# A change to a kernel

A Trainium2 kernel in Tile. Each change is traced through the code before it is run; then its result is given, and at the end why.

## The inputs

From the reference program:

~~~python
D_MODEL = 1024
BATCH = 1
SEQ = 1024
DEPTH = 2
CTX_LEN = 256
GRID_W = 64
LRU_WIDTH = 512
LRU_HEADS = 8
LRU_BLOCK = LRU_WIDTH // LRU_HEADS
CONV_W = 4
LRU_C = 8.0
DA_HEADS = 4
DA_HEAD_DIM = 64
DA_V_DIM = 2 * DA_HEAD_DIM
DA_WIDTH = DA_HEADS * DA_V_DIM
Q_BLOCK = 128
ROPE_BASE = 10000.0
IN_EVEN = 2 * LRU_WIDTH + 3 * DA_WIDTH
IN_SPLITS = (LRU_WIDTH, 2 * LRU_WIDTH, 2 * LRU_WIDTH + DA_WIDTH, 2 * LRU_WIDTH + 2 * DA_WIDTH)
FNET_GROUPS = 4
FNET_GROUP_DIM = D_MODEL // FNET_GROUPS
N_GROUPS = 4
EXPERTS_PER_GROUP = 8
N_EXPERTS = N_GROUPS * EXPERTS_PER_GROUP
TOP_K = 2
EXPERT_FF = 512
MOE_BLOCK = 128
LN_EPS = 1e-6
ALPHA = (2.0 * DEPTH) ** 0.25
BETA = (8.0 * DEPTH) ** -0.25
kernel_name = "hybrid_rglru_diffattn_fnet_hmoe_dit"
_first_inputs = setup_inputs
_narrow_inputs = setup_inputs
~~~

The reference program's inputs, by name, type and shape:

~~~text
x: float32 [1, 1024, 1024]
c: float32 [1, 1024]
ctx: float32 [1, 256, 1024]
c_ctx: float32 [1024]
ada_w: float32 [2, 1024, 6144]
ada_b: float32 [2, 6144]
ln_g: float32 [2, 2, 1024]
ln_b: float32 [2, 2, 1024]
ev_w_in: float32 [1, 1024, 2560]
ev_conv_w: float32 [1, 4, 512]
ev_conv_b: float32 [1, 512]
ev_gate_a_w: float32 [1, 2, 8, 64, 64]
ev_gate_a_b: float32 [1, 2, 512]
ev_gate_x_w: float32 [1, 2, 8, 64, 64]
ev_gate_x_b: float32 [1, 2, 512]
ev_lru_lambda: float32 [1, 2, 512]
ev_da_lambda: float32 [1, 4, 64]
ev_da_subln: float32 [1, 128]
ev_w_out: float32 [1, 1024, 1024]
od_w_out: float32 [1, 1024, 1024]
od_b_out: float32 [1, 1024]
moe_wg: float32 [2, 1024, 4]
moe_bg: float32 [2, 4]
moe_wf: float32 [2, 1024, 32]
moe_bf: float32 [2, 32]
moe_w1: float32 [2, 32, 1024, 512]
moe_w3: float32 [2, 32, 1024, 512]
moe_w2: float32 [2, 32, 512, 1024]
~~~

## The kernel

This version passes the check below. Parts that the changes do not touch are left out, as marked.

~~~python
import math
from contextlib import ExitStack
import numpy as np
import concourse.bass as bass
import concourse.tile as tile
from concourse import mybir
from concourse.masks import make_identity
F32 = mybir.dt.float32
F16 = mybir.dt.float16
BF16 = mybir.dt.bfloat16
I32 = mybir.dt.int32
AF = mybir.ActivationFunctionType
OP = mybir.AluOpType
AX = mybir.AxisListType
PSUM = bass.MemoryType.PSUM
DRAM = bass.MemoryType.DRAM
D = 1024
SEQ = 1024
CTX = 256
NT = SEQ // 128
NKC = D // 128
DEPTH = 2
LRU_W = 512
HEADS = 4
HD = 64
FF = 512
NE = 32
NG = 4
EPG = 8
GRID_W = 64
EPS = 1e-6
ALPHA = (2.0 * DEPTH) ** 0.25
WS = 256.0
XS = 16.0
UN = 1.0 / (WS * XS)
PS_SC = 4096.0
class K:
    def __init__(self, ctx, tc, io):
        nc = tc.nc
        self.tc, self.nc, self.io = tc, nc, io
        self.const = ctx.enter_context(tc.tile_pool(name="const", bufs=1))
        self.dram = ctx.enter_context(tc.tile_pool(name="dram", bufs=1, space=DRAM))
        self.vec = ctx.enter_context(tc.tile_pool(name="vec", bufs=1))
        self.small = ctx.enter_context(tc.tile_pool(name="small", bufs=4))
        c = self.const
        self.id16 = c.tile([128, 128], F16, name="id16")
        make_identity(nc, self.id16)
        self.id32 = c.tile([128, 128], F32, name="id32")
        make_identity(nc, self.id32)
        self.xs = c.tile([128, NT, D], F32, name="xs")
        self.ada = self.dram.tile([DEPTH, 2, 6 * D], F32, name="ada")
        self.trow = self.dram.tile([SEQ, 2 * D], F16, name="trow")
        self.ybuf = self.dram.tile([2 * SEQ, D], F32, name="ybuf")
        self.logit = c.tile([128, NT, NG + NE], F32, name="logit")
    def bcast(self, t, ap, width):
        self.nc.sync.dma_start(t, bass.AP(tensor=ap.tensor, offset=ap.offset, ap=[[0, 128], [1, width]]))
    def split(self, hi, lo, src, scale):
        self.nc.scalar.activation(hi, src, AF.Copy, scale=scale)
        self.nc.vector.scalar_tensor_tensor(lo, src, scale, hi, op0=OP.mult, op1=OP.subtract)
    def rsqrt(self, out, v, n, tag):
        nc = self.nc
        t = self.small.tile([128, n], F32, name="rsq_t_" + tag)
        y = out
        yi = out.bitcast(I32)
        nc.vector.tensor_scalar(yi, v.bitcast(I32), 1, None, op0=OP.logical_shift_right)
        nc.vector.tensor_scalar(yi, yi, -1.0, float(0x5F3759DF), op0=OP.mult, op1=OP.add)
        for _ in range(4):
            nc.vector.tensor_tensor(t, y, y, op=OP.mult)
            nc.vector.tensor_tensor(t, t, v, op=OP.mult)
            nc.vector.tensor_scalar(t, t, -0.5, 1.5, op0=OP.mult, op1=OP.add)
            nc.vector.tensor_tensor(y, y, t, op=OP.mult)
    def stats(self, src, tag):
        nc = self.nc
        st = self.small.tile([128, 2, 6], F32, name="st_" + tag)
        for i in range(2):
            nc.vector.bn_stats(st[:, i, :], src[:, i * 512:(i + 1) * 512])
        mv = self.small.tile([128, 2], F32, name="mv_" + tag)
        nc.vector.bn_aggr(mv, st)
        v = self.small.tile([128, 1], F32, name="ve_" + tag)
        nc.vector.tensor_scalar(v, mv[:, 1:2], EPS, None, op0=OP.add)
        r = self.small.tile([128, 1], F32, name="rs_" + tag)
        self.rsqrt(r, v, 1, tag)
        return mv[:, 0:1], r
    def norm_affine(self, out, src, mul, add, tag):
        nc = self.nc
        mean, r = self.stats(src, tag)
        nc.vector.scalar_tensor_tensor(out, src, mean, mul, op0=OP.subtract, op1=OP.mult)
        nc.vector.scalar_tensor_tensor(out, out, r, add, op0=OP.mult, op1=OP.add)
class PostMix:
    def __init__(self, k, l, ctx, ysc):
        nc, tc, io = k.nc, k.tc, k.io
        self.k, self.l = k, l
        self.wk = ctx.enter_context(tc.tile_pool(name=f"pm{l}", bufs=2))
        c1 = ctx.enter_context(tc.tile_pool(name=f"pmc{l}", bufs=1))
        self.ps = ctx.enter_context(tc.tile_pool(name=f"pmp{l}", bufs=2, space=PSUM))
        v = {}
        for name, i in (("g1", 2), ("sh2", 3), ("sc2", 4)):
            v[name] = c1.tile([128, D], F32, name=name)
            k.bcast(v[name], k.ada[l, 0, i * D:(i + 1) * D], D)
        nc.vector.tensor_scalar(v["g1"], v["g1"], ysc, None, op0=OP.mult)
        for name in ("ln_g", "ln_b"):
            v[name] = c1.tile([128, D], F32, name=name)
            k.bcast(v[name], io[name][l, 0], D)
        self.v = v
        wr = c1.tile([128, NKC, NG + NE], F32, name="wr")
        nc.sync.dma_start(wr[:, :, :NG], io["moe_wg"][l].rearrange("(c p) n -> p c n", p=128))
        nc.sync.dma_start(wr[:, :, NG:], io["moe_wf"][l].rearrange("(c p) n -> p c n", p=128))
        self.wrh = c1.tile([128, NKC, NG + NE], F16, name="wrh")
        self.wrl = c1.tile([128, NKC, NG + NE], F16, name="wrl")
        k.split(self.wrh, self.wrl, wr, WS)
        self.br = c1.tile([128, NG + NE], F32, name="br")
        k.bcast(self.br[:, :NG], io["moe_bg"][l], NG)
        k.bcast(self.br[:, NG:], io["moe_bf"][l], NE)
    def tile_(self, j, y):
        k, nc, v = self.k, self.k.nc, self.v
        x = k.xs[:, j]
        z = self.wk.tile([128, D], F32, name="z")
# ... lines 118 to 122 left out
        t = self.wk.tile([128, D], F32, name="t")
        k.norm_affine(t, x, v["sc2"], v["sh2"], "b")
        thl = self.wk.tile([128, 2, D], F16, name="thl")
        k.split(thl[:, 0], thl[:, 1], t, XS)
        nc.sync.dma_start(k.trow[j * 128:(j + 1) * 128, :], thl.rearrange("p a d -> p (a d)"))
        tT = []
        for a in range(2):
            p = self.ps.tile([128, NKC, 128], F16, name="tp")
            for c in range(NKC):
                nc.tensor.transpose(p[:, c, :], thl[:, a, c * 128:(c + 1) * 128], k.id16)
            s = self.wk.tile([128, NKC, 128], F16, name=f"tT{a}")
            if a:
                nc.vector.tensor_copy(s, p)
            else:
                nc.scalar.activation(s, p, AF.Copy)
            tT.append(s)
        pl = self.ps.tile([128, NG + NE], F32, name="pl", bufs=1)
        for i, (a, w) in enumerate(((0, self.wrh), (0, self.wrl), (1, self.wrh))):
# ... lines 141 to 144 left out
def routing(k, l, ctx, pool):
    nc, tc = k.nc, k.tc
    wk = ctx.enter_context(tc.tile_pool(name=f"rt{l}", bufs=1))
    ps = ctx.enter_context(tc.tile_pool(name=f"rtp{l}", bufs=1, space=PSUM))
    BIG = 1.0e30
    def T(shape, name, dt=F32):
        return wk.tile(shape, dt, name=name)
    g = k.logit[:, :, :NG]
    f = k.logit[:, :, NG:]
    tt, ts, stt = nc.vector.tensor_tensor, nc.vector.tensor_scalar, nc.vector.scalar_tensor_tensor
    def iota(n, name, base=0, mult=0, pattern=None):
        t = T([128, n], name)
        nc.gpsimd.iota(t, pattern=pattern or [[1, n]], base=base, channel_multiplier=mult,
                       allow_small_or_imprecise_dtypes=True)
        return t
    io32 = iota(NE, "io32")
    io128 = iota(128, "io128")
    io256 = iota(256, "io256")
    tok1 = iota(NT * 2, "tok1", base=1, mult=2, pattern=[[256, NT], [1, 2]])
    def first_max(src, n, mx, tag):
        nc.vector.tensor_reduce(mx, src, axis=AX.X, op=OP.max)
        eq = T([128, NT, n], "eq" + tag)
        tt(eq, src, mx[:, :, None].to_broadcast([128, NT, n]), op=OP.is_equal)
        key = T([128, NT, n], "key" + tag)
        ts(key, eq, -1024.0, 1024.0, op0=OP.mult, op1=OP.add)
        tt(key, key, io32[:, None, :n].to_broadcast([128, NT, n]), op=OP.add)
        ix = T([128, NT], "ix" + tag)
        nc.vector.tensor_reduce(ix, key, axis=AX.X, op=OP.min)
        tt(eq, io32[:, None, :n].to_broadcast([128, NT, n]), ix[:, :, None].to_broadcast([128, NT, n]),
           op=OP.is_equal)
        return eq
    gm = T([128, NT], "gm")
    gsel = first_max(g, NG, gm, "g")
# ... lines 178 to 189 left out
    E = T([128, NT, 2, NE], "E")
    v1, v2 = T([128, NT], "v1"), T([128, NT], "v2")
    e0 = first_max(fm, NE, v1, "0")
    nc.vector.tensor_copy(E[:, :, 0, :], e0)
    stt(fm, e0, -4.0 * BIG, fm, op0=OP.mult, op1=OP.add)
    e1 = first_max(fm, NE, v2, "1")
    nc.vector.tensor_copy(E[:, :, 1, :], e1)
    gate = pool.tile([128, NT, 2], F32, name="gate")
# ... lines 198 to 203 left out
    tt(gate[:, :, 1], gate[:, :, 0], ex, op=OP.mult)
    cb = T([128, NT, NE], "cb", BF16)
    tt(cb, e0, e1, op=OP.add)
    tri = T([128, 128], "tri", BF16)
# ... lines 208 to 212 left out
    pr = ps.tile([128, NT, NE], F32, name="pr")
    pt = ps.tile([128, NT, NE], F32, name="pt")
    nc.tensor.matmul(pr.rearrange("p t e -> p (t e)"), tri, cb.rearrange("p t e -> p (t e)"), start=True, stop=True)
    nc.tensor.matmul(pt.rearrange("p t e -> p (t e)"), ones, cb.rearrange("p t e -> p (t e)"), start=True, stop=True)
    tot = T([128, NT, NE], "tot")
    nc.vector.tensor_copy(tot, pt)
    pre = T([128, NT + 1, NE], "pre")
    nc.vector.memset(pre[:, 0, :], 0.0)
    for j in range(NT):
        tt(pre[:, j + 1, :], pre[:, j, :], tot[:, j, :], op=OP.add)
    cnt = pool.tile([128, NE], I32, name="cnt")
    nc.vector.tensor_copy(cnt, pre[:, NT, :])
    R = T([128, NT, NE], "R")
    tt(R, pr, pre[:, :NT, :], op=OP.add)
    RE = T([128, NT, 2, NE], "RE")
    tt(RE, E, R[:, :, None, :].to_broadcast([128, NT, 2, NE]), op=OP.mult)
    rank = T([128, NT, 2], "rank")
    nc.vector.tensor_reduce(rank, RE, axis=AX.X, op=OP.add)
    ei = T([128, NT, 2], "ei")
    tt(RE, E, io32[:, None, None, :].to_broadcast([128, NT, 2, NE]), op=OP.mult)
    nc.vector.tensor_reduce(ei, RE, axis=AX.X, op=OP.add)
    ri = T([128, NT, 2], "ri", I32)
# ... lines 235 to 237 left out
    ts(rlo, ri, 127, None, op0=OP.bitwise_and)
    col, rl = T([128, NT, 2], "col"), T([128, NT, 2], "rl")
    nc.vector.tensor_copy(col, rhi)
    stt(col, ei, 8.0, col, op0=OP.mult, op1=OP.add)
    nc.vector.tensor_copy(rl, rlo)
    tab = ps.tile([128, 256], F32, name="tab")
    for j in range(NT):
        for a in range(2):
            oh = wk.tile([128, 128], F16, name="oh", bufs=3)
            ts(oh, io128, rl[:, j, a:a + 1], None, op0=OP.is_equal)
            vv = wk.tile([128, 256], F16, name="vv", bufs=3)
            ts(vv, io256, col[:, j, a:a + 1], tok1[:, 2 * j + a:2 * j + a + 1], op0=OP.is_equal, op1=OP.mult)
            nc.tensor.matmul(tab, oh, vv, start=(j == 0 and a == 0), stop=(j == NT - 1 and a == 1))
    pair = pool.tile([128, 256], I32, name="pair")
    ts(pair, tab, -1.0, None, op0=OP.add)
    ptok = pool.tile([128, 256], I32, name="ptok")
    ts(ptok, pair, 1, None, op0=OP.logical_shift_right)
    return gate, pair, ptok, cnt
def moe(k, l, ctx):
    nc, tc, io = k.nc, k.tc, k.io
    keep = ctx.enter_context(tc.tile_pool(name=f"mk{l}", bufs=1))
# ... lines 259 to 261 left out
    with ExitStack() as ectx:
        raw = ectx.enter_context(tc.tile_pool(name=f"raw{l}", bufs=3))
        wp = ectx.enter_context(tc.tile_pool(name=f"wp{l}", bufs=10))
        wk = ectx.enter_context(tc.tile_pool(name=f"ex{l}", bufs=2))
        ps = ectx.enter_context(tc.tile_pool(name=f"exp{l}", bufs=1, space=PSUM))
        NB = 3
        xg = [keep.tile([128, 2 * D], F16, name=f"xg{i}") for i in range(NB)]
        for t in xg:
            nc.gpsimd.memset(t, 0.0)
        w1, w3, w2 = io["moe_w1"][l], io["moe_w3"][l], io["moe_w2"][l]
        state = {"n": 0}
        def load(e):
            W = {}
            for name, src in (("1", w1[e]), ("3", w3[e]), ("2", w2[e])):
                n = src.shape[1]
                nch = 2048 // n
                for half in range(2):
                    r = raw.tile([128, nch, n], F32, name="raw", tag="raw")
                    rows = src[half * nch * 128:(half + 1) * nch * 128]
                    nc.sync.dma_start(r, rows.rearrange("(c p) n -> p c n", p=128))
                    h = wp.tile([128, nch, n], F16, name="wh", tag="wh")
                    lo = wp.tile([128, nch, n], F16, name="wl", tag="wl")
                    k.split(h, lo, r, WS)
                    for c in range(nch):
                        W[name, half * nch + c] = (h[:, c, :], lo[:, c, :])
            return W
        def block(e, b, W):
            col = e * 8 + b
            g = xg[state["n"] % NB]
            state["n"] += 1
            nc.gpsimd.indirect_dma_start(
                out=g, out_offset=None, in_=k.trow,
                in_offset=bass.IndirectOffsetOnAxis(ap=ptok[:, col:col + 1], axis=0),
                bounds_check=SEQ - 1, oob_is_err=False)
            xT = []
            for a in range(2):
                p = ps.tile([128, NKC, 128], F16, name="px", tag="px", bufs=2)
                for c in range(NKC):
                    nc.tensor.transpose(p[:, c, :], g[:, a * D + c * 128:a * D + (c + 1) * 128], k.id16)
                s = wk.tile([128, NKC, 128], F16, name=f"xT{a}")
                if a:
                    nc.vector.tensor_copy(s, p)
                else:
                    nc.scalar.activation(s, p, AF.Copy)
                xT.append(s)
            h1 = ps.tile([128, FF], F32, name="h1")
            h3 = ps.tile([128, FF], F32, name="h3")
            for hp, w in ((h1, "1"), (h3, "3")):
                for c in range(NKC):
                    wh, wl = W[w, c]
                    nc.tensor.matmul(hp, xT[0][:, c, :], wh, start=(c == 0), stop=False)
                    nc.tensor.matmul(hp, xT[0][:, c, :], wl, start=False, stop=False)
                    nc.tensor.matmul(hp, xT[1][:, c, :], wh, start=False, stop=(c == NKC - 1))
            s1 = wk.tile([128, FF], F32, name="s1")
            nc.scalar.activation(s1, h1, AF.Silu, scale=UN)
            gs = wk.tile([128, FF], F32, name="gs")
            nc.vector.scalar_tensor_tensor(gs, h3, UN * XS, s1, op0=OP.mult, op1=OP.mult)
            gh = wk.tile([128, FF], F16, name="gh")
            gl = wk.tile([128, FF], F16, name="gl")
            nc.scalar.activation(gh, gs, AF.Copy)
            nc.vector.tensor_tensor(gl, gs, gh, op=OP.subtract)
            p = ps.tile([128, 2, FF // 128, 128], F16, name="pg")
            for a, t in ((0, gh), (1, gl)):
                for c in range(FF // 128):
                    nc.tensor.transpose(p[:, a, c, :], t[:, c * 128:(c + 1) * 128], k.id16)
            gT = wk.tile([128, 2, FF // 128, 128], F16, name="gT")
            nc.vector.tensor_copy(gT, p)
            y = wk.tile([128, D], F32, name="y")
            for n in range(2):
                py = ps.tile([128, 512], F32, name="py", tag="py", bufs=2)
                for c in range(FF // 128):
                    wh, wl = W["2", c]
                    s = slice(n * 512, (n + 1) * 512)
                    nc.tensor.matmul(py, gT[:, 0, c, :], wh[:, s], start=(c == 0), stop=False)
                    nc.tensor.matmul(py, gT[:, 0, c, :], wl[:, s], start=False, stop=False)
                    nc.tensor.matmul(py, gT[:, 1, c, :], wh[:, s], start=False, stop=(c == FF // 128 - 1))
                nc.scalar.activation(y[:, s], py, AF.Copy, scale=UN)
            nc.gpsimd.indirect_dma_start(
                out=k.ybuf, out_offset=bass.IndirectOffsetOnAxis(ap=pair[:, col:col + 1], axis=0),
                in_=y, in_offset=None, bounds_check=2 * SEQ - 1, oob_is_err=False)
        def more(e, b, W, c):
            if b < 8:
                with tc.If(c > b * 128):
                    block(e, b, W)
                    more(e, b + 1, W, c)
        for e in range(NE):
            W = load(e)
            block(e, 0, W)
            c = nc.values_load(cnt[0:1, e:e + 1], min_val=0, max_val=SEQ)
            more(e, 1, W, c)
    with ExitStack() as cctx:
        v1 = cctx.enter_context(tc.tile_pool(name=f"cv{l}", bufs=1))
        wk = cctx.enter_context(tc.tile_pool(name=f"cb{l}", bufs=3))
        v = {}
        v["g2"] = v1.tile([128, D], F32, name="g2")
        k.bcast(v["g2"], k.ada[l, 0, 5 * D:6 * D], D)
        for name in ("ln_g", "ln_b"):
            v[name] = v1.tile([128, D], F32, name=name)
            k.bcast(v[name], io[name][l, 1], D)
        yr = k.ybuf.rearrange("(j p a) d -> j p (a d)", p=128, a=2)
        for j in range(NT):
            y = wk.tile([128, 2, D], F32, name="yc")
            nc.sync.dma_start(y.rearrange("p a d -> p (a d)"), yr[j])
            m = wk.tile([128, D], F32, name="m")
            nc.scalar.activation(m, y[:, 0], AF.Copy, scale=gate[:, j, 0:1])
            nc.vector.scalar_tensor_tensor(m, y[:, 1], gate[:, j, 1:2], m, op0=OP.mult, op1=OP.add)
            nc.gpsimd.tensor_tensor(m, m, v["g2"], op=OP.mult)
# ... lines 369 to 371 left out
def fourier_tables():
    n = np.arange(SEQ // 2, dtype=np.int64)[:, None]
    def parts(a, s):
        a = a * s
        hi = a.astype(np.float16)
        return hi, (a - hi.astype(np.float64)).astype(np.float16)
    def ang(k, per):
        return 2.0 * np.pi * ((n[:per // 2 if per == SEQ else per] * k[None, :]) % per) / per
    ke, ko = np.arange(0, SEQ // 2, 2), np.arange(1, SEQ // 2, 2)
    te = np.concatenate([np.cos(ang(ke, SEQ)), np.sin(ang(ke, SEQ))], axis=1)
# ... lines 382 to 386 left out
    for name, t in (("te", te), ("to", to), ("cd", np.cos(a)), ("sd", np.sin(a))):
        out[name + "_h"], out[name + "_l"] = parts(t, WS)
    return out
def fnet(k, l, ctx):
    nc, tc, io = k.nc, k.tc, k.io
    GD = 256
    yp = ctx.enter_context(tc.tile_pool(name="fy", bufs=1))
    YH = yp.tile([128, NKC, SEQ], F16, name="YH")
    YL = yp.tile([128, NKC, SEQ], F16, name="YL")
    pm = None
    with ExitStack() as fctx:
        c1 = fctx.enter_context(tc.tile_pool(name="fc", bufs=1))
        AH = c1.tile([128, NKC, 512], F16, name="AH")
        AL = c1.tile([128, NKC, 512], F16, name="AL")
        BH = c1.tile([128, NKC, 512], F16, name="BH")
        BL = c1.tile([128, NKC, 512], F16, name="BL")
        NH = c1.tile([128, NKC], F16, name="NH")
        NL = c1.tile([128, NKC], F16, name="NL")
        tab = {}
        for name in ("te", "to", "cd", "sd"):
            for a in ("_h", "_l"):
                ap = io[name + a]
                t = c1.tile([128, ap.shape[0] // 128, ap.shape[1]], F16, name=name + a)
                nc.sync.dma_start(t, ap.rearrange("(c p) n -> p c n", p=128))
                tab[name + a] = t
        with ExitStack() as hctx:
            c2 = hctx.enter_context(tc.tile_pool(name="fh", bufs=1))
            wk = hctx.enter_context(tc.tile_pool(name="fw", bufs=2))
            ps = hctx.enter_context(tc.tile_pool(name="fp", bufs=2, space=PSUM))
            sc = c2.tile([128, D], F32, name="sc1")
            sh = c2.tile([128, D], F32, name="sh1")
            k.bcast(sh, k.ada[l, 0, 0:D], D)
            k.bcast(sc, k.ada[l, 0, D:2 * D], D)
            UV = {}
            for u in "uv":
                for a in "hl":
                    UV[u, a] = c2.tile([128, NT // 2, D], F16, name=u + a)
            for j in range(NT // 2):
                h = []
                for i, jj in enumerate((j, j + NT // 2)):
                    t = wk.tile([128, D], F32, name=f"h{i}")
                    k.norm_affine(t, k.xs[:, jj], sc, sh, f"f{i}")
                    h.append(t)
                for u, op in (("u", OP.add), ("v", OP.subtract)):
                    t = wk.tile([128, D], F32, name="f" + u)
                    nc.gpsimd.tensor_tensor(t, h[0], h[1], op=op)
                    k.split(UV[u, "h"][:, j], UV[u, "l"][:, j], t, XS)
            s = UN / 32.0 * XS
            nc.vector.memset(BH[:, :, 0:1], 0.0)
            nc.vector.memset(BL[:, :, 0:1], 0.0)
            for dc in range(NKC):
                for u, tb, o in (("u", "te", 0), ("v", "to", 256)):
                    p = ps.tile([128, 512], F32, name="pf" + u)
                    for j in range(NT // 2):
# ... lines 441 to 444 left out
                        nc.tensor.matmul(p, UV[u, "l"][:, j, sl], tab[tb + "_h"][:, j], start=False, stop=last)
                    k.split(AH[:, dc, o:o + 256], AL[:, dc, o:o + 256], p[:, 0:256], s)
                    if u == "u":
                        k.split(NH[:, dc:dc + 1], NL[:, dc:dc + 1], p[:, 256:257], s)
                        k.split(BH[:, dc, 1:256], BL[:, dc, 1:256], p[:, 257:512], s)
                    else:
                        k.split(BH[:, dc, 256:512], BL[:, dc, 256:512], p[:, 256:512], s)
        with ExitStack() as dctx:
            wk = dctx.enter_context(tc.tile_pool(name="dw", bufs=2))
            ps = dctx.enter_context(tc.tile_pool(name="dp", bufs=2, space=PSUM))
            s = UN / 16.0
            def three(p, sth, stl, mh, ml, kc):
                nc.tensor.matmul(p, sth, mh, start=(kc == 0), stop=False)
                nc.tensor.matmul(p, stl, mh, start=False, stop=False)
                nc.tensor.matmul(p, sth, ml, start=False, stop=(kc == 1))
            for g in range(D // GD):
                for m in range(2):
                    P = ps.tile([128, 512], F32, name="P")
                    Q = ps.tile([128, 512], F32, name="Q")
                    N = ps.tile([128, 1], F32, name="N")
# ... lines 465 to 475 left out
                    qs = wk.tile([128, 512], F32, name="qs")
                    nc.scalar.activation(qs, Q, AF.Copy, scale=s)
                    y = wk.tile([128, SEQ], F32, name="y")
                    st = nc.vector.scalar_tensor_tensor
                    for o, src in ((0, slice(0, 256)), (1, slice(256, 512))):
                        st(y[:, o:512:2], P[:, src], s, qs[:, src], op0=OP.mult, op1=OP.subtract)
                    st(y[:, 1022:512:-2], P[:, 1:256], s, qs[:, 1:256], op0=OP.mult, op1=OP.add)
                    st(y[:, 1023:512:-2], P[:, 256:512], s, qs[:, 256:512], op0=OP.mult, op1=OP.add)
                    nc.vector.tensor_scalar(y[:, 512:513], N, s, None, op0=OP.mult)
                    dc = 2 * g + m
                    k.split(YH[:, dc], YL[:, dc], y, XS)
    with ExitStack() as octx:
        wr = octx.enter_context(tc.tile_pool(name="ow", bufs=2))
        wc = octx.enter_context(tc.tile_pool(name="owc", bufs=1))
        ps = octx.enter_context(tc.tile_pool(name="op", bufs=2, space=PSUM))
        WH, WL = load_split(k, wr, wc, io["od_w_out"][0], "od")
        pm = PostMix(k, l, octx, UN)
        gb = wc.tile([128, D], F32, name="gb")
# ... lines 494 to 498 left out
def load_split(k, wr, wc, src, name):
    H = wc.tile([128, NKC, D], F16, name=name + "H")
    L = wc.tile([128, NKC, D], F16, name=name + "L")
    for c in range(0, NKC, 2):
        r = wr.tile([128, 2, D], F32, name="raw")
        k.nc.sync.dma_start(r, src[c * 128:(c + 2) * 128].rearrange("(c p) n -> p c n", p=128))
        k.split(H[:, c:c + 2], L[:, c:c + 2], r, WS)
    return H, L
def out_proj(k, ps, YH, YL, WH, WL, j):
    ys = []
    t = slice(j * 128, (j + 1) * 128)
    for n in range(2):
        s = slice(n * 512, (n + 1) * 512)
        p = ps.tile([128, 512], F32, name=f"yo{n}")
        for c in range(NKC):
            k.nc.tensor.matmul(p, YH[:, c, t], WH[:, c, s], start=(c == 0), stop=False)
            k.nc.tensor.matmul(p, YH[:, c, t], WL[:, c, s], start=False, stop=False)
            k.nc.tensor.matmul(p, YL[:, c, t], WH[:, c, s], start=False, stop=(c == NKC - 1))
        ys.append(p)
    return ys
def rope_tables():
    nf = HD // 4
    t = np.arange(SEQ)
    row = (t // GRID_W).astype(np.float32)
    col = (t % GRID_W).astype(np.float32)
    freqs = (np.float32(10000.0) ** (-np.arange(nf, dtype=np.float32) / np.float32(nf))).astype(np.float32)
    p = np.arange(128)
    axis, half, f = (p % 64) // 32, (p % 32) // 16, p % 16
    ang = np.where(axis[:, None] == 0, row[None, :], col[None, :]).astype(np.float32) * freqs[f][:, None]
    c = np.cos(ang).astype(np.float32)
    s = np.sin(ang).astype(np.float32)
    return {"rope_c": c, "rope_s": np.where(half[:, None] == 0, -s, s).astype(np.float32)}
def ada_terms(k, todo):
    with ExitStack() as ctx:
        _ada_terms(k, todo, ctx)
def _ada_terms(k, todo, ctx):
    nc, tc, io = k.nc, k.tc, k.io
    raw = ctx.enter_context(tc.tile_pool(name="adar", bufs=2))
    row = ctx.enter_context(tc.tile_pool(name="adao", bufs=2))
    ps = ctx.enter_context(tc.tile_pool(name="adap", bufs=2, space=PSUM))
    for l, nb in todo:
        s = slice(nb * 512, (nb + 1) * 512)
        w = raw.tile([128, NKC, 512], F32, name="aw")
        nc.sync.dma_start(w, io["ada_w"][l][:, s].rearrange("(p c) n -> p c n", c=NKC))
        p = ps.tile([2, 512], F32, name="pa")
        for c in range(NKC):
            nc.tensor.matmul(p, k.cs[:, c, :], w[:, c, :], start=(c == 0), stop=(c == NKC - 1))
        r = row.tile([2, 512], F32, name="ar")
        b = row.tile([2, 512], F32, name="ab")
        nc.sync.dma_start(b, bass.AP(tensor=io["ada_b"].tensor, offset=io["ada_b"][l, s].offset, ap=[[0, 2], [1, 512]]))
        nc.vector.tensor_tensor(r, p, b, op=OP.add)
        if (nb // 2) in (1, 4):
            nc.vector.tensor_scalar(r, r, 1.0, None, op0=OP.add)
        nc.sync.dma_start(k.ada[l, :, s], r)
def even_mixer(k, l, ctx):
    nc, tc, io = k.nc, k.tc, k.io
    NTA = NT + CTX // 128
    NA = SEQ + CTX
    mm = nc.tensor.matmul
    tt, ts, stt = nc.vector.tensor_tensor, nc.vector.tensor_scalar, nc.vector.scalar_tensor_tensor
    act = nc.scalar.activation
    outp = ctx.enter_context(tc.tile_pool(name="eo", bufs=1))
    RH = outp.tile([128, NKC, SEQ], F16, name="RH")
    RL = outp.tile([128, NKC, SEQ], F16, name="RL")
    win = io["ev_w_in"][0]
    ac = ctx.enter_context(tc.tile_pool(name="adac", bufs=1))
    actx = ctx.enter_context(ExitStack())
    hp = actx.enter_context(tc.tile_pool(name="hT", bufs=1))
    H = [hp.tile([128, NKC, NA], F16, name=f"H{a}") for a in range(2)]
    c2 = ac.tile([128, NKC, 2], F32, name="c2")
    nc.sync.dma_start(c2[:, :, 0], io["c"].rearrange("o (p c) -> p (o c)", c=NKC))
    nc.sync.dma_start(c2[:, :, 1], io["c_ctx"].rearrange("(p c) -> p c", c=NKC))
    k.cs = ac.tile([128, NKC, 2], F32, name="cs")
    act(k.cs, c2, AF.Silu)
    ada_terms(k, [(l, b) for b in range(4)])
    with ExitStack() as hctx:
        c1 = hctx.enter_context(tc.tile_pool(name="hc", bufs=1))
        wk = hctx.enter_context(tc.tile_pool(name="hw", bufs=3))
        ps = hctx.enter_context(tc.tile_pool(name="hp", bufs=2, space=PSUM))
        mod = {}
        for i, who in ((0, "x"), (1, "c")):
            for name, o in (("sh", 0), ("sc", 1)):
                t = c1.tile([128, D], F32, name=name + who)
                k.bcast(t, k.ada[l, i, o * D:(o + 1) * D], D)
                mod[name + who] = t
        for j in range(NTA):
            cx = j < CTX // 128
            src = io["ctx"][0, j * 128:(j + 1) * 128] if cx else io["x"][0, (j - 2) * 128:(j - 1) * 128]
            x = wk.tile([128, D], F32, name="xin")
            nc.sync.dma_start(x, src)
            who = "c" if cx else "x"
            t = wk.tile([128, D], F32, name="t")
            k.norm_affine(t, x, mod["sc" + who], mod["sh" + who], "h")
            thl = wk.tile([128, 2, D], F16, name="thl")
            k.split(thl[:, 0], thl[:, 1], t, XS)
            for a in range(2):
                p = ps.tile([128, NKC, 128], F16, name="tp")
# ... lines 596 to 598 left out
                if a:
                    nc.vector.tensor_copy(o, p)
                else:
                    act(o, p, AF.Copy)
    def load_w(wr, wc, col, n, name):
        Wh = wc.tile([128, NKC, n], F16, name=name + "h")
        Wl = wc.tile([128, NKC, n], F16, name=name + "l")
        for c in range(0, NKC, 4):
            r = wr.tile([128, 4, n], F32, name="wraw")
            nc.sync.dma_start(r, win[c * 128:(c + 4) * 128, col:col + n].rearrange("(c p) n -> p c n", p=128))
            k.split(Wh[:, c:c + 4], Wl[:, c:c + 4], r, WS)
        return Wh, Wl
    def proj(p, Wh, Wl, f, t0, n):
        for c in range(NKC):
            mm(p, Wh[:, c, f], H[0][:, c, t0:t0 + n], start=(c == 0), stop=False)
            mm(p, Wh[:, c, f], H[1][:, c, t0:t0 + n], start=False, stop=False)
            mm(p, Wl[:, c, f], H[0][:, c, t0:t0 + n], start=False, stop=(c == NKC - 1))
    with ExitStack() as lctx:
        c1 = lctx.enter_context(tc.tile_pool(name="lc", bufs=1))
        wr = lctx.enter_context(tc.tile_pool(name="lr", bufs=1))
        wk = lctx.enter_context(tc.tile_pool(name="lw", bufs=2))
        w1 = lctx.enter_context(tc.tile_pool(name="lw1", bufs=1))
        ps = lctx.enter_context(tc.tile_pool(name="lp", bufs=1, space=PSUM))
        G = CTX + 2
        NL = G + SEQ
        NCH = LRU_W // 128
        cw = c1.tile([128, 4, NCH], F32, name="cw")
        nc.sync.dma_start(cw, io["ev_conv_w"][0].rearrange("k (c p) -> p k c", p=128))
        cb = c1.tile([128, NCH], F32, name="cb")
        nc.sync.dma_start(cb, io["ev_conv_b"][0].rearrange("(c p) -> p c", p=128))
        gb = c1.tile([128, 2, 2, NCH], F32, name="gb")
        nc.sync.dma_start(gb[:, 0], io["ev_gate_a_b"][0].rearrange("d (c p) -> p d c", p=128))
        nc.sync.dma_start(gb[:, 1], io["ev_gate_x_b"][0].rearrange("d (c p) -> p d c", p=128))
        lam = c1.tile([128, 2, NCH], F32, name="lam")
        nc.sync.dma_start(lam, io["ev_lru_lambda"][0].rearrange("d (c p) -> p d c", p=128))
        gw = c1.tile([128, 2, 2, NCH, 128], F32, name="gw")
        nc.gpsimd.memset(gw, 0.0)
        for a, src in enumerate((io["ev_gate_a_w"], io["ev_gate_x_w"])):
            for b in range(2):
                for d in range(2):
                    nc.sync.dma_start(gw[b * 64:(b + 1) * 64, a, d, :, b * 64:(b + 1) * 64],
                                      src[0, d, b::2].rearrange("h i j -> i h j"))
        S = [128, 2, NCH]
        e, q, q2, sp = (c1.tile(S, F32, name=n) for n in ("spe", "spq", "spq2", "sp"))
        stt(e, lam, -1.0, lam, op0=OP.mult, op1=OP.max)
        act(e, e, AF.Exp, scale=-1.0)
        ts(q, e, 2.0, None, op0=OP.add)
# ... lines 646 to 656 left out
        gh, gl = load_w(wr, w1, 0, LRU_W, "wg")
        xh, xl = load_w(wr, w1, LRU_W, LRU_W, "wx")
        for fc in range(NCH):
            f = slice(fc * 128, (fc + 1) * 128)
            px = ps.tile([128, 3, 512], F32, name="px")
# ... lines 662 to 664 left out
            xp = w1.tile([128, NL + 3], F32, name="xp")
# ... lines 666 to 670 left out
            xc = wk.tile([128, NL], F32, name="xc")
# ... lines 672 to 675 left out
            for d in range(2):
                g = []
                for a in range(2):
                    pg = ps.tile([128, 3, 512], F32, name="pg")
# ... lines 680 to 683 left out
                    s = w1.tile([128, NL], F32, name=f"sg{a}")
# ... lines 685 to 689 left out
                rc = w1.tile([128, NL], F32, name="rc")
# ... lines 691 to 699 left out
                hh = w1.tile([128, NL], F32, name=f"hh{d}")
# ... lines 701 to 708 left out
            pg = ps.tile([128, 3, 512], F32, name="pg")
            for i in range(2):
                proj(pg[:, i], gh, gl, f, CTX + i * 512, 512)
            ge = w1.tile([128, SEQ], F32, name="ge")
# ... lines 713 to 718 left out
    V = [sp16[:, a * NTA * 512:(a + 1) * NTA * 512].rearrange("p (j n) -> p j n", j=NTA) for a in range(2)]
    rc = spare[:, NTA * 512:NTA * 512 + SEQ]
    rs = spare[:, NTA * 512 + SEQ:NTA * 512 + 2 * SEQ]
    with ExitStack() as wctx:
        wr = wctx.enter_context(tc.tile_pool(name="vr", bufs=2))
        wc = wctx.enter_context(tc.tile_pool(name="vw", bufs=1))
        ps = wctx.enter_context(tc.tile_pool(name="vps", bufs=2, space=PSUM))
        wh, wl = load_w(wr, wc, 2048, 512, "wv")
        for j in range(NTA):
            p = ps.tile([128, 512], F32, name="pv")
# ... lines 729 to 734 left out
    QK = []
    qctx_ = ctx.enter_context(ExitStack())
    qk = qctx_.enter_context(tc.tile_pool(name="qk", bufs=1, side="right"))
    with ExitStack() as qctx:
        wr = qctx.enter_context(tc.tile_pool(name="qr", bufs=2))
        c1 = qctx.enter_context(tc.tile_pool(name="qc", bufs=1))
        w1 = qctx.enter_context(tc.tile_pool(name="qw", bufs=1))
        ps = qctx.enter_context(tc.tile_pool(name="qps", bufs=2, space=PSUM))
# ... lines 743 to 745 left out
        def rope(t, tag):
            s = w1.tile([128, SEQ], F32, name="rsw")
            nc.vector.stream_shuffle(s, t, swap)
            nc.gpsimd.tensor_tensor(s, s, rs, op=OP.mult)
            nc.vector.tensor_tensor(t, t, rc, op=OP.mult)
            nc.vector.tensor_tensor(t, t, s, op=OP.add)
        for h in range(HEADS):
# ... lines 753 to 755 left out
            qf = w1.tile([128, SEQ], F32, name="qf")
            kf = w1.tile([128, NA], F32, name="kf")
            for i in range(2):
                p = ps.tile([128, 512], F32, name="pq")
                proj(p, qh, ql, f, CTX + i * 512, 512)
                act(qf[:, i * 512:(i + 1) * 512], p, AF.Copy, scale=UN)
            for t0, n in ((0, 256), (256, 512), (768, 512)):
                p = ps.tile([128, 512], F32, name="pq")
# ... lines 764 to 767 left out
            QH, QL = (w1.tile([128, SEQ], F16, name="Q" + a) for a in "hl")
            KH, KL = (w1.tile([128, NA], F16, name="K" + a) for a in "hl")
            k.split(QH, QL, qf, XS)
            k.split(KH, KL, kf, XS)
            Q, KK = [], []
            for s in range(2):
                hs = slice(s * 64, (s + 1) * 64)
                t = qk.tile([128, SEQ], F16, name=f"Q{h}{s}")
# ... lines 776 to 779 left out
                for a, src in enumerate((KH, KL)):
                    t = qk.tile([128, NA], F16, name=f"K{h}{s}{a}")
# ... lines 782 to 787 left out
    with ExitStack() as tctx:
        c1 = tctx.enter_context(tc.tile_pool(name="tc", bufs=1))
        wk = tctx.enter_context(tc.tile_pool(name="tw", bufs=2))
        sm = tctx.enter_context(tc.tile_pool(name="tsm", bufs=4))
        ps = tctx.enter_context(tc.tile_pool(name="tps", bufs=1, space=PSUM))
        lv = c1.tile([128, 4, HD], F32, name="lv")
        k.bcast(lv.rearrange("p a d -> p (a d)"), io["ev_da_lambda"][0], 4 * HD)
        nlam = c1.tile([128, 1], F32, name="nlam")
        lp = c1.tile([128, 2, HD], F32, name="lp")
        ls = c1.tile([128, 2], F32, name="ls")
# ... lines 798 to 803 left out
        sub = c1.tile([128, 1], F32, name="sub")
        nc.sync.dma_start(sub, io["ev_da_subln"][0].rearrange("(p o) -> p o", o=1))
        ts(sub, sub, (1.0 - lam_init) * XS, None, op0=OP.mult)
        ESC = HD ** -0.5 / (XS * XS)
        for h in range(HEADS):
            f = slice(h * 128, (h + 1) * 128)
            Q, KK = QK[h]
            oh = wk.tile([128, NT, 128], F32, name="oh")
            ss = sm.tile([128, NT], F32, name="ss")
            for qb in range(NT):
                qs = slice(qb * 128, (qb + 1) * 128)
                P, sums = [], []
                for s in range(2):
                    p = ps.tile([128, 3, 512], F32, name=f"S{s}")
# ... lines 818 to 822 left out
                    m = sm.tile([128, 1], F32, name=f"m{s}")
                    nc.vector.tensor_reduce(m, pf, axis=AX.X, op=OP.max)
                    ts(m, m, -ESC, None, op0=OP.mult)
                    e = wk.tile([128, NA], F32, name=f"P{s}")
                    z = sm.tile([128, 1], F32, name=f"z{s}")
# ... lines 828 to 830 left out
                c = sm.tile([128, 1], F32, name="cc")
# ... lines 832 to 834 left out
                iw = sm.tile([128, 1], F32, name="iw")
                stt(iw, c, -1.0, c, op0=OP.mult, op1=OP.max)
                ts(iw, iw, 1.0, None, op0=OP.add)
                w = sm.tile([128, 1], F32, name="w")
                nc.vector.reciprocal(w, iw)
                ts(w, w, PS_SC, None, op0=OP.mult)
                fo = sm.tile([128, 1], F32, name="fo")
# ... lines 842 to 845 left out
                ah = wk.tile([128, NA], F16, name="ah")
                lo = wk.tile([128, NA], F16, name="al")
                act(ah, P[0], AF.Copy, scale=w)
                stt(lo, P[0], w, ah, op0=OP.mult, op1=OP.subtract)
                aT = wk.tile([128, 2 * NTA, 128], F16, name="aT")
                for o in range(0, 2 * NTA, 8):
                    n = min(8, 2 * NTA - o)
                    p = ps.tile([128, 8, 128], F16, name="tp")
# ... lines 854 to 860 left out
                po = ps.tile([128, 128], F32, name="pq")
# ... lines 862 to 866 left out
                jk = wk.tile([128, 128], F32, name="jk")
                act(jk, oh[:, qb], AF.Square, accum_out=ss[:, qb:qb + 1])
            r = sm.tile([128, NT], F32, name="rr")
            ts(ss, ss, 1.0 / 128, EPS, op0=OP.mult, op1=OP.add)
            k.rsqrt(r, ss, NT, "o")
            for qb in range(NT):
                on = wk.tile([128, 128], F32, name="on")
                ts(on, oh[:, qb], r[:, qb:qb + 1], None, op0=OP.mult)
                p = ps.tile([128, 128], F32, name="tp")
# ... lines 876 to 880 left out
    with ExitStack() as octx:
        wr = octx.enter_context(tc.tile_pool(name="ow", bufs=2))
        wc = octx.enter_context(tc.tile_pool(name="owc", bufs=1))
        ps = octx.enter_context(tc.tile_pool(name="ops", bufs=2, space=PSUM))
        WH, WL = load_split(k, wr, wc, io["ev_w_out"][0], "ev")
# ... lines 886 to 889 left out
_INS = ["x", "c", "ctx", "c_ctx", "ada_w", "ada_b", "ln_g", "ln_b", "ev_w_in", "ev_conv_w", "ev_conv_b",
# ... lines 891 to 893 left out
def build(ctx, tc, io):
    k = K(ctx, tc, io)
    for l in range(DEPTH):
        with ExitStack() as c:
            (even_mixer if l % 2 == 0 else fnet)(k, l, c)
        with ExitStack() as c:
            moe(k, l, c)
    k.nc.sync.dma_start(io["out"][0].rearrange("(j p) d -> p j d", p=128), k.xs)
def kernel(**inputs):
# ... lines 903 to 908 left out
    io = {n: nc.dram_tensor(n, a.shape, mybir.dt.from_np(a.dtype), kind="ExternalInput").ap()
          for n, a in arrays.items()}
    io["out"] = nc.dram_tensor("out", (1, SEQ, D), F32, kind="ExternalOutput").ap()
# ... lines 912 to 917 left out
~~~

## The check

Each version is built for the chip and then run in the instruction-level simulator with its race detector on. The run must end, and the outputs must be finite and agree with the reference within bounds. A version can fail by a data race, a semaphore race, a deadlock, NaN or inf, wrong values, a read of memory that it has not written, or a refusal by the build. The simulator fills memory that was never written with NaN and refuses most reads of bytes that still belong to an earlier tile. Tile gives a tile its slot at its first write; tiles of one tag take their slots in the order in which the code first writes them, while other ready work may be reordered; a deadlock over slots is found when the kernel is built.

## Change 1, to the kernel above

~~~diff
--- before.py
+++ after.py
@@ -60,15 +60,19 @@
     def rsqrt(self, out, v, n, tag):
         nc = self.nc
         t = self.small.tile([128, n], F32, name="rsq_t_" + tag)
-        y = out
+        h = self.small.tile([128, n], F32, name="rsq_h_" + tag)
         yi = out.bitcast(I32)
+        stt = nc.vector.scalar_tensor_tensor
         nc.vector.tensor_scalar(yi, v.bitcast(I32), 1, None, op0=OP.logical_shift_right)
+        nc.vector.tensor_scalar(h, v, -0.5, None, op0=OP.mult)
         nc.vector.tensor_scalar(yi, yi, -1.0, float(0x5F3759DF), op0=OP.mult, op1=OP.add)
-        for _ in range(4):
-            nc.vector.tensor_tensor(t, y, y, op=OP.mult)
-            nc.vector.tensor_tensor(t, t, v, op=OP.mult)
-            nc.vector.tensor_scalar(t, t, -0.5, 1.5, op0=OP.mult, op1=OP.add)
-            nc.vector.tensor_tensor(y, y, t, op=OP.mult)
+        for _ in range(3):
+            if n == 1:
+                stt(t, out, h, out, op0=OP.mult, op1=OP.mult)
+            else:
+                nc.vector.tensor_tensor(t, out, out, op=OP.mult)
+                nc.vector.tensor_tensor(t, t, h, op=OP.mult)
+            stt(out, t, 1.5, out, op0=OP.add, op1=OP.mult)
     def stats(self, src, tag):
         nc = self.nc
         st = self.small.tile([128, 2, 6], F32, name="st_" + tag)
@@ -260,32 +264,43 @@
         gate, pair, ptok, cnt = routing(k, l, rctx, keep)
     vc = ExitStack()
     with ExitStack() as ectx:
-        raw = ectx.enter_context(tc.tile_pool(name=f"raw{l}", bufs=3))
-        wp = ectx.enter_context(tc.tile_pool(name=f"wp{l}", bufs=10))
+        NRAW, AHEAD = 6, 4
+        raw = ectx.enter_context(tc.tile_pool(name=f"raw{l}", bufs=NRAW))
+        wp = ectx.enter_context(tc.tile_pool(name=f"wp{l}", bufs=6 + AHEAD))
         wk = ectx.enter_context(tc.tile_pool(name=f"ex{l}", bufs=2))
+        w1p = ectx.enter_context(tc.tile_pool(name=f"ey{l}", bufs=1))
         ps = ectx.enter_context(tc.tile_pool(name=f"exp{l}", bufs=1, space=PSUM))
-        NB = 3
+        NB = 2
         xg = [keep.tile([128, 2 * D], F16, name=f"xg{i}") for i in range(NB)]
         for t in xg:
             nc.gpsimd.memset(t, 0.0)
-        w1, w3, w2 = io["moe_w1"][l], io["moe_w3"][l], io["moe_w2"][l]
         state = {"n": 0}
-        def load(e):
-            W = {}
-            for name, src in (("1", w1[e]), ("3", w3[e]), ("2", w2[e])):
-                n = src.shape[1]
-                nch = 2048 // n
-                for half in range(2):
-                    r = raw.tile([128, nch, n], F32, name="raw", tag="raw")
-                    rows = src[half * nch * 128:(half + 1) * nch * 128]
-                    nc.sync.dma_start(r, rows.rearrange("(c p) n -> p c n", p=128))
-                    h = wp.tile([128, nch, n], F16, name="wh", tag="wh")
-                    lo = wp.tile([128, nch, n], F16, name="wl", tag="wl")
-                    k.split(h, lo, r, WS)
-                    for c in range(nch):
-                        W[name, half * nch + c] = (h[:, c, :], lo[:, c, :])
-            return W
-        def block(e, b, W):
+        parts = []
+        for e in range(NE):
+            for name, src in (("1", io["moe_w1"][l, e]), ("3", io["moe_w3"][l, e]), ("2", io["moe_w2"][l, e])):
+                nch = 2048 // src.shape[1]
+                parts += [(e, name, half * nch, nch, src) for half in range(2)]
+        loaded, W = [], {}
+        done = [0]
+        def fetch(upto):
+            while len(loaded) < min(upto, len(parts)):
+                e, name, c0, nch, src = parts[len(loaded)]
+                r = raw.tile([128, nch, src.shape[1]], F32, name="raw", tag="raw")
+                nc.sync.dma_start(r, src[c0 * 128:(c0 + nch) * 128].rearrange("(c p) n -> p c n", p=128))
+                loaded.append(r)
+        def ready(upto):
+            while done[0] < min(upto, len(parts)):
+                i = done[0]
+                fetch(i + 1)
+                e, name, c0, nch, src = parts[i]
+                h = wp.tile([128, nch, src.shape[1]], F16, name="wh", tag="wh")
+                lo = wp.tile([128, nch, src.shape[1]], F16, name="wl", tag="wl")
+                k.split(h, lo, loaded[i], WS)
+                for c in range(nch):
+                    W[e, name, c0 + c] = (h[:, c, :], lo[:, c, :])
+                done[0] += 1
+                fetch(done[0] + NRAW)
+        def gather(e, b):
             col = e * 8 + b
             g = xg[state["n"] % NB]
             state["n"] += 1
@@ -293,31 +308,36 @@
                 out=g, out_offset=None, in_=k.trow,
                 in_offset=bass.IndirectOffsetOnAxis(ap=ptok[:, col:col + 1], axis=0),
                 bounds_check=SEQ - 1, oob_is_err=False)
+            return g
+        def turn(g, extra=""):
             xT = []
             for a in range(2):
                 p = ps.tile([128, NKC, 128], F16, name="px", tag="px", bufs=2)
                 for c in range(NKC):
                     nc.tensor.transpose(p[:, c, :], g[:, a * D + c * 128:a * D + (c + 1) * 128], k.id16)
-                s = wk.tile([128, NKC, 128], F16, name=f"xT{a}")
+                s = (w1p if extra else wk).tile([128, NKC, 128], F16, name=f"xT{a}{extra}")
                 if a:
                     nc.vector.tensor_copy(s, p)
                 else:
                     nc.scalar.activation(s, p, AF.Copy)
                 xT.append(s)
+            return xT
+        def block(e, b, xT):
+            col = e * 8 + b
             h1 = ps.tile([128, FF], F32, name="h1")
             h3 = ps.tile([128, FF], F32, name="h3")
             for hp, w in ((h1, "1"), (h3, "3")):
                 for c in range(NKC):
-                    wh, wl = W[w, c]
+                    wh, wl = W[e, w, c]
                     nc.tensor.matmul(hp, xT[0][:, c, :], wh, start=(c == 0), stop=False)
                     nc.tensor.matmul(hp, xT[0][:, c, :], wl, start=False, stop=False)
                     nc.tensor.matmul(hp, xT[1][:, c, :], wh, start=False, stop=(c == NKC - 1))
-            s1 = wk.tile([128, FF], F32, name="s1")
+            s1 = w1p.tile([128, FF], F32, name="s1")
             nc.scalar.activation(s1, h1, AF.Silu, scale=UN)
-            gs = wk.tile([128, FF], F32, name="gs")
+            gs = w1p.tile([128, FF], F32, name="gs")
             nc.vector.scalar_tensor_tensor(gs, h3, UN * XS, s1, op0=OP.mult, op1=OP.mult)
-            gh = wk.tile([128, FF], F16, name="gh")
-            gl = wk.tile([128, FF], F16, name="gl")
+            gh = w1p.tile([128, FF], F16, name="gh")
+            gl = w1p.tile([128, FF], F16, name="gl")
             nc.scalar.activation(gh, gs, AF.Copy)
             nc.vector.tensor_tensor(gl, gs, gh, op=OP.subtract)
             p = ps.tile([128, 2, FF // 128, 128], F16, name="pg")
@@ -325,12 +345,13 @@
                 for c in range(FF // 128):
                     nc.tensor.transpose(p[:, a, c, :], t[:, c * 128:(c + 1) * 128], k.id16)
             gT = wk.tile([128, 2, FF // 128, 128], F16, name="gT")
-            nc.vector.tensor_copy(gT, p)
+            nc.vector.tensor_copy(gT[:, 0], p[:, 0])
+            nc.scalar.activation(gT[:, 1], p[:, 1], AF.Copy)
             y = wk.tile([128, D], F32, name="y")
             for n in range(2):
                 py = ps.tile([128, 512], F32, name="py", tag="py", bufs=2)
                 for c in range(FF // 128):
-                    wh, wl = W["2", c]
+                    wh, wl = W[e, "2", c]
                     s = slice(n * 512, (n + 1) * 512)
                     nc.tensor.matmul(py, gT[:, 0, c, :], wh[:, s], start=(c == 0), stop=False)
                     nc.tensor.matmul(py, gT[:, 0, c, :], wl[:, s], start=False, stop=False)
@@ -339,16 +360,21 @@
             nc.gpsimd.indirect_dma_start(
                 out=k.ybuf, out_offset=bass.IndirectOffsetOnAxis(ap=pair[:, col:col + 1], axis=0),
                 in_=y, in_offset=None, bounds_check=2 * SEQ - 1, oob_is_err=False)
-        def more(e, b, W, c):
+        def more(e, b, c):
             if b < 8:
                 with tc.If(c > b * 128):
-                    block(e, b, W)
-                    more(e, b + 1, W, c)
+                    block(e, b, turn(gather(e, b), "x"))
+                    more(e, b + 1, c)
+        xT = turn(gather(0, 0))
+        ready(6)
         for e in range(NE):
-            W = load(e)
-            block(e, 0, W)
+            ready(6 * (e + 1))
+            block(e, 0, xT)
+            if e + 1 < NE:
+                xT = turn(gather(e + 1, 0))
+            ready(6 * (e + 1) + AHEAD)
             c = nc.values_load(cnt[0:1, e:e + 1], min_val=0, max_val=SEQ)
-            more(e, 1, W, c)
+            more(e, 1, c)
     with ExitStack() as cctx:
         v1 = cctx.enter_context(tc.tile_pool(name=f"cv{l}", bufs=1))
         wk = cctx.enter_context(tc.tile_pool(name=f"cb{l}", bufs=3))
~~~

### Trace

1. Hunks in order.
- `rsqrt`: new `small` tag `rsq_h_*`, three rounds instead of four, fused `stt` forms, separate code for n == 1.
- Pools: `raw` 3 to 6 bufs, `wp` still 10 (6 + 4), new one-buffer pool `ey` (`w1p`), `NB` 3 to 2.
- `load` becomes `parts`, `fetch` and `ready`; keys become `W[e, name, chunk]`.
- `gather` and `turn` leave `block`; `turn` has tags `xT0/xT1` in `wk` and `xT0x/xT1x` in `w1p`.
- `s1, gs, gh, gl` move to `w1p`.
- The `gT` copy is split between VectorE and ScalarE, both reading PSUM `pg`.
- The driver loop turns block 0 of expert e+1, and splits four parts ahead, before `more(e)`.

2. `rsqrt` algebra. `h` = -0.5·v. For n == 1, `stt(t, out, h, out, mult, mult)` gives (y·h)·y = -0.5·v·y², and `stt(out, t, 1.5, out, op0=OP.add, op1=OP.mult)` gives (t + 1.5)·y, the Newton step. For n = 8 (tag "o") the two `tensor_tensor` lines form the same t, since a [128,8] `h` could not be a per-partition scalar. The scalar `h` is [128,1] fp32, a legal pointer scalar. `h` is written before the loop, `out` through `yi` before the first read. All tiles start at partition 0, so the different-quadrant hazard does not arise.

3. Is one round fewer enough? The seed error is about 3.4e-2. One step gives 1.5·e² ≈ 1.8e-3, then 4.7e-6, then about 3e-11. That is below fp32 rounding, so three rounds suffice.

4. Space in the MoE phase, in bytes per partition.
- const: 256 + 512 + 32768 + 1152 = 34688.
- keep: 64 + 1024 + 1024 + 128 + 2·4096 = 10432.
- raw: 6·8192 = 49152. wp: 2 tags·10·4096 = 81920.
- wk: (2048 + 2048 + 2048 + 4096)·2 = 20480. w1p: 2048·4 + 1024·2 = 10240.
- Sum: 206912. Against 224 − 16 = about 208 KiB, this leaves about 5,900.

`small` must fit there. With 32-byte padding one `stats` tag takes (64 + 5·32)·4 = 896. The printed tags are "b", "h", "f0", "f1"; if the unseen lines of `tile_` and of the combine step add two, six tags take 5376 and "o" another 256, so 5632. The total is then 212544, about 300 bytes short of the limit. Without padding `small` is under 2.5 KiB. It fits on this count, though the number of tags in left-out lines is not known. No printed line allocates from `vec`.

5. Does `fetch` overrun `raw`? `ready` at i = 0 does `fetch(1)`, splits part 0, then `fetch(7)`: part 6 takes the slot of part 0, whose only reader, the split, is already emitted. In general `fetch(done + 6)` reaches index done+5, which reuses index done−1, already split. Middle: done = 50 loads up to index 55 into the slot of 49. At the end `min(upto, len(parts))` stops at 192. No load waits for a later split.

6. Does `ready` overrun `wp`? For e = 0: `ready(6)` splits 0–5; after block 0, `ready(10)` splits 6–9. Ten slots are used and part 0 is still held for `more(0)`. For e = 1: `ready(12)` splits 10 and 11 into the slots of 0 and 1, after `more(0)` was emitted. Then `ready(16)` splits 12–15 into slots of 2–5, also expert 0's. In general, before `more(e)` the highest index is 6e+9, reusing 6e−1, a part of expert e−1. The parts 6e to 6e+5 that `more(e)` reads survive. At e = 31 `ready(196)` is capped at 192. Every slot wait points to something earlier in program order.

7. Could the sync queue block itself? A raw load waits for a split, which waits for readers in `block(e-1)` or `more(e-1)`. Those need gathers on gpsimd, transposes and matmuls, none of which needs a later sync load. `fetch` and `ready` are never called inside `tc.If`. No cycle appears.

8. Keys. w1 and w3 have n = 512, nch = 4, so c0 is 0 or 4 and chunks 0–7 exist; w2 has n = 1024, nch = 2, chunks 0–3. `block` reads `W[e, w, c]` for c < 8 and `W[e, "2", c]` for c < 4. `ready(6 * (e + 1))` precedes `block(e, 0, xT)`, so the keys exist with this expert's data.

9. Does `more(e)` destroy the early `xT` of expert e+1? It calls `turn(..., "x")`, whose tiles are `xT0x/xT1x` in `w1p`. The carried pair lives in `wk` with two slots: one for e, one for e+1. `turn` for e+2 reuses the slots of e, last read by `block(e, 0)`. The carried tiles are therefore intact even when all seven conditional blocks run.

10. `xg` with two buffers. Expert e+1's gather is read by its transposes before `more(e)` gathers again, so an overwrite is an ordinary write-after-read that Tile orders on the tile. Both buffers are cleared by `memset`, and rows skipped by `bounds_check` (pair −1, shifted to a huge index) keep finite stale data whose results are skipped by the scatter's bound too.

11. The split `gT` copy. `p` is 2·4·128·2 = 2048 bytes, one bank. VectorE reads `p[:, 0]` and ScalarE `p[:, 1]`. The Trainium skill's PSUM page says two engines reading one bank and quadrant collide, disjoint columns included. Is it ordered? Tile serialises any same-bank pair of two engines within a tensor, and these are two reads of the one tile `p`. The halves are disjoint in `gT`, and the matmuls wait for both. The reads are fp16 at aligned offsets, which that page allows.

12. PSUM count: px 2, h1, h3, pg, py 2 = 7 of 8 banks, unchanged. `s1`, `gs`, `gh`, `gl` with one buffer only make the next block wait for the readers already emitted.

13. Weighing. No ordering, value or key fault was found. The riskiest new access is the two-engine read of `pg`, closed by Tile's same-bank ordering; the riskiest quantity is space, where step 4 leaves hundreds of bytes in the padded case. The forecast is a pass, with a build refusal for space as the main alternative.

Verdict before the run: it passes the check (chance of passing: 81 in 100).

### Result

The version passed the check.

## Why change 1 passed

A near version deadlocked:

~~~text
DeadlockException: Deadlock detected!
Tile wh_9186 (needed by I-9188, InstActivation from kernel.py::58) is waiting for a slot of tag 'wh' (without tag= or offset=, a tile's tag is its name) of pool 'wp0' (bufs=10); all of that tag's slots are held by wh_8079, wh_8095, wh_8101, wh_8107, wh_8113, wh_8119, wh_8252, wh_8258, wh_8264, wh_8270.
Tile xT0_8303 (needed by I-8290, BassTileConditionalBlock from kernel.py::365) is waiting for a slot of tag 'xT0' (without tag= or offset=, a tile's tag is its name) of pool 'ex0' (bufs=2); only 1 of that tag's slots is held (by xT0_8239), but this control-flow block can't start until as many are free as its body uses.
[cut]
~~~

From that version to this one:

~~~diff
--- before.py
+++ after.py
@@ -310,5 +310,5 @@
                 bounds_check=SEQ - 1, oob_is_err=False)
             return g
-        def turn(g):
+        def turn(g, extra=""):
             xT = []
             for a in range(2):
@@ -316,5 +316,5 @@
                 for c in range(NKC):
                     nc.tensor.transpose(p[:, c, :], g[:, a * D + c * 128:a * D + (c + 1) * 128], k.id16)
-                s = wk.tile([128, NKC, 128], F16, name=f"xT{a}")
+                s = (w1p if extra else wk).tile([128, NKC, 128], F16, name=f"xT{a}{extra}")
                 if a:
                     nc.vector.tensor_copy(s, p)
@@ -364,5 +364,5 @@
             if b < 8:
                 with tc.If(c > b * 128):
-                    block(e, b, turn(gather(e, b)))
+                    block(e, b, turn(gather(e, b), "x"))
                     more(e, b + 1, c)
         xT = turn(gather(0, 0))
~~~

The easiest place to break was slot admission for the conditional blocks. The loop carries `xT = turn(gather(e + 1, 0))` across `more(e, 1, c)`, so one `xT0` slot stays held until `block(e + 1, 0, xT)` runs after the conditionals.

The near version's conditionals called plain `turn(gather(e, b))`, drawing `xT0` from the same two-slot pool. Its message states the deciding rule: a control-flow block "can't start until as many are free as its body uses". It reports one of two slots held, by `xT0_8239`, likely the carried tile. The nested body, up to seven turns, evidently needed both.

The carried tile is released only after the conditional, and the conditional waits for that release. The `wh` wait is likely downstream: ten tiles held matches expert e's six parts plus `AHEAD` = 4, and the six are still needed by the blocked conditionals.

The line that prevents this is `block(e, b, turn(gather(e, b), "x"))`, with `(w1p if extra else wk)` and the name `f"xT{a}{extra}"`. Conditionals now use `xT0x`/`xT1x`, which nothing outside them holds. The conditional's `gT`, `y`, `s1`, `gs`, `gh` and `gl` are not carried by the driver loop either.

The trace in hindsight. Step 9 decided it by finding separate tags, but it argued only that the carried pair is not overwritten. Steps 6 and 7 argued slot waits by program order and never tested a conditional's admission; step 13 then ranked the `pg` read and space highest. The counts recompute: 206912 bytes, about 5,900 left, 5632 for padded `small`, about 300 spare; highest part 6e+9 reusing 6e−1; seven PSUM banks. Step 4 guessed two tags in left-out lines; the pass settles that the space fits, not that number. The pass also settles three Newton rounds within the check's bounds and the split `gT` copy in the simulator; a chip run is not run.

To carry over. When a prefetch carries a tile across a `tc.If`, check that the conditional's whole nested body can get its slots while that tile is held; a shared tag with too few bufs deadlocks the build if that tile can be released only after the conditional, even if program order looks acyclic.
